# A change to a kernel

A Trainium2 kernel in raw Bass. Each change is traced through the code before it is run; then its result is given, and at the end why.

## The inputs

From the reference program:

~~~python
D_MODEL = 1024
BATCH = 1
SEQ = 256
DEPTH = 1
N_META = 16
D_SSM = D_MODEL // 2
SSM_GROUP = 16
N_SSM_GROUPS = D_SSM // SSM_GROUP
SSM_STATE = 64
D_CONV = D_MODEL // 2
CONV_WIDTH = 31
N_EXPERTS = 32
TOP_K = 4
D_EXPERT = D_MODEL
SWIGLU_LIMIT = 7.0
SWIGLU_ALPHA = 1.702
RMS_EPS = 1e-6
LN_EPS = 1e-5
DT_MIN = 1e-3
DT_MAX = 1e-1
D_IN_PROJ = D_SSM + 2 * D_CONV + 2 * D_MODEL
kernel_name = "hybrid_s5_conformer_moe_block"
~~~

The reference program's inputs, by name, type and shape:

~~~text
x: float32 [1, 256, 1024]
meta_tokens: float32 [16, 1024]
norm_mix_g: float32 [1, 1024]
w_in: float32 [1, 1024, 3584]
ssm_a_re: float32 [1, 32, 64]
ssm_a_im: float32 [1, 32, 64]
ssm_log_dt: float32 [1, 32]
ssm_b_re: float32 [1, 32, 64, 16]
ssm_b_im: float32 [1, 32, 64, 16]
ssm_c_re: float32 [1, 32, 16, 64]
ssm_c_im: float32 [1, 32, 16, 64]
ssm_d: float32 [1, 512]
w_s5_lin: float32 [1, 512, 1024]
w_s5_gate: float32 [1, 512, 1024]
conv_dw_w: float32 [1, 31, 1, 512]
conv_dw_b: float32 [1, 512]
conv_ln_g: float32 [1, 512]
conv_ln_b: float32 [1, 512]
w_conv_out: float32 [1, 512, 1024]
w_out: float32 [1, 1024, 1024]
norm_ffn_g: float32 [1, 1024]
router_w: float32 [1, 1024, 32]
router_b: float32 [1, 32]
w_gate_up: float32 [1, 32, 1024, 2048]
b_gate_up: float32 [1, 32, 2048]
w_down: float32 [1, 32, 1024, 1024]
b_down: float32 [1, 32, 1024]
norm_final_g: float32 [1024]
~~~

## The kernel

This version passes the check below. Parts that the changes do not touch are left out, as marked.

~~~python
from contextlib import ExitStack
import numpy as np
import concourse.bass as bass
from concourse import mybir
F32 = mybir.dt.float32
BF16 = mybir.dt.bfloat16
I32 = mybir.dt.int32
ALU = mybir.AluOpType
ACT = mybir.ActivationFunctionType
AX_X = mybir.AxisListType.X
P = 128
D = 1024
KT = D // P
S = 256
ST = S // P
META = 16
L = S + META
# ... lines 18 to 20 left out
QB = NB // MT
TAPS = 31
# ... lines 23 to 35 stand in the diff
NSLOT = 12
MSLOT = 7
# ... lines 38 to 45 left out
MAGIC = 1.5 * 2.0 ** 23
# ... lines 47 to 49 left out
def build(nc, T, out):
    with ExitStack() as ctx:
        def sb(name, shape, dt=F32):
            return ctx.enter_context(nc.sbuf_tensor(name, shape, dt))
        def sem(name):
            return ctx.enter_context(nc.semaphore(name))
# ... lines 56 to 58 left out
        A_AT = B_AT + KT * L
        ring = sb("ring", [P, A_AT + 4096])
        rY, rG, rB, rA = (ring, Y_AT), (ring, G_AT), (ring, B_AT), (ring, A_AT)
        rC = sb("rC", [P, 4096])
        rD = sb("rD", [P, 3 * QB * L])
        rE = sb("rE", [P, 2 * QB * L])
# ... lines 65 to 70 left out
        def view(r, at, *dims, rows=P, dt=F32):
            n = 1
            for d in dims:
                n *= d
            words = n // 2 if dt == BF16 else n
            if isinstance(r, tuple):
                r, at = r[0], r[1] + at
            v = r[0:rows, at:at + words]
            if dt != F32:
                v = v.bitcast(dt)
            if len(dims) == 2:
                v = v.rearrange("p (a b) -> p a b", b=dims[1])
            if len(dims) == 3:
                v = v.rearrange("p (a b c) -> p a b c", b=dims[1], c=dims[2])
            if len(dims) == 4:
                v = v.rearrange("p (a b c d) -> p a b c d", b=dims[1], c=dims[2], d=dims[3])
            return v
# ... lines 88 to 127 left out
        h2 = view(rX, 0, ST, D)
        gffn = view(rF, 0, D)
        gfin = view(ring, KT * SLOT, D)
        rw = view(rU, 0, KT, EXP)
        rb = view(rU, 256, EXP)
        bgu = view(rA, 0, 2 * D, rows=96)
        bg2 = view(rA, 2048, 2 * D, rows=96, dt=BF16)
        bp = view(rW, 0, 2 * D, rows=96, dt=BF16)
        hf = view(rA, 0, ST, D)
# ... lines 137 to 173 stand in the diff
        ones = sb("ones", [P, P])
        invc = sb("invc", [P, P])
        seg = view(rC, D, 8)
        pidx = sb("pidx", [P, 1])
# ... lines 178 to 189 left out
        ldt = view(rG, 768, 2, rows=NB)
        dts = view(rG, 770, 2, rows=NB)
        xs = view(rG, 780, 6, 16)
        pc = sb("pc", [P, 4, NB])
# ... lines 194 to 210 stand in the diff
        h_tr, h_dve, gmix_in, gmix_tr = sem("h_tr"), sem("h_dve"), sem("gmix_in"), sem("gmix_tr")
        par_tr, par_cols, disc_rows = sem("par_tr"), sem("par_cols"), sem("disc_rows")
# ... lines 213 to 225 left out
        plan_tr, plan_cols, plan_mm, plan_sel, plan = (sem("plan_tr"), sem("plan_cols"), sem("plan_mm"),
                                                       sem("plan_sel"), sem("plan"))
        onehot_ready, gather_mm, xT_ready = sem("onehot_ready"), sem("gather_mm"), sem("xT_ready")
        gu_done, dn_done, g1_ready, sg_ready, act_ready = (sem("gu_done"), sem("dn_done"), sem("g1_ready"),
                                                           sem("sg_ready"), sem("act_ready"))
        wsel_ready, act_tr, sel_tr, actT_ready, selT_ready = (sem("wsel_ready"), sem("act_tr"), sem("sel_tr"),
                                                              sem("actT_ready"), sem("selT_ready"))
        y_ready, scattered, blk_step, l1_ready, m_ready = (sem("y_ready"), sem("scattered"), sem("blk_step"),
                                                           sem("l1_ready"), sem("m_ready"))
        stored, bq_zero, bgu_in, rw_in, bias_parts = (sem("stored"), sem("bq_zero"), sem("bgu_in"), sem("rw_in"),
                                                      sem("bias_parts"))
        result = [sem(f"result{n}") for n in range(ST)]
        gated, rw_ready, h2_tr, wo_mm, final_scale = (sem("gated"), sem("rw_ready"), sem("h2_tr"), sem("wo_mm"),
                                                      sem("final_scale"))
        taps_ready, conv_mm, conv_sb, tap_in, shifts, cw_ready = (sem("taps_ready"), sem("conv_mm"), sem("conv_sb"),
                                                                  sem("tap_in"), sem("shifts"), sem("cw_ready"))
# ... lines 242 to 247 stand in the diff
        wco = T["w_conv_out"][0].rearrange("(k p) n -> p k n", p=P)
        wout = T["w_out"][0].rearrange("(k p) n -> p k n", p=P)
# ... lines 250 to 271 left out
        def used_up(eng, n):
# ... lines 273 to 280 left out
            else:
                eng.wait_ge(wo_mm, 2 * ST)
# ... lines 283 to 295 stand in the diff
            sp.dma_start(xin[0:P, 0, :], T["x"][0, 0:P, :]).then_inc(x_in[0], 16)
            sp.dma_start(xin[0:P, 1, :], T["x"][0, P:S, :]).then_inc(x_in[1], 16)
            def load(n):
                if n >= MSLOT:
                    used_up(sp, n - MSLOT)
                dims = (KT, 256) if n < N_IN else ((MT, 512) if n < N_LOADS - 4 else (2, 1024))
# ... lines 302 to 309 stand in the diff
            for n, (b, c) in enumerate((("ssm_b_re", "ssm_c_re"), ("ssm_b_im", "ssm_c_im"))):
                sp.dma_start(bn[:, n, :, :], T[b][0].rearrange("g p h -> (g p) h").rearrange("(b q) h -> q b h", q=P)
                             ).then_inc(bc_in, 16)
                sp.dma_start(cn[:, n, :, :], T[c][0].rearrange("g h p -> (g h) p").rearrange("(m q) p -> q m p", q=P)
                             ).then_inc(bc_in, 16)
            for name, at, n in (("ssm_d", 8, 4), ("conv_dw_b", 12, 4), ("conv_ln_g", 16, 4), ("conv_ln_b", 20, 4),
                                ("norm_ffn_g", 24, 8)):
                sp.dma_start(rows1[at:at + n, :], T[name].rearrange("o (m p) -> (o m) p", p=P)).then_inc(rows_in, 16)
# ... lines 318 to 335 left out
            sp.dma_start(h2[:, 0, :], T["x"][0, 0:P, :]).then_inc(xres_in, 16)
            sp.dma_start(h2[:, 1, :], T["x"][0, P:S, :]).then_inc(xres_in, 16)
# ... lines 338 to 340 left out
            for c in range(3):
                sp.dma_start(bgu[32 * c:32 * c + 32, :], T["b_gate_up"][0]).then_inc(bgu_in, 16)
            sp.dma_start(rw, T["router_w"][0].rearrange("(k p) e -> p k e", p=P)).then_inc(rw_in, 16)
            sp.dma_start(rb, T["router_b"][0:1, :].to_broadcast([P, EXP])).then_inc(rw_in, 16)
# ... lines 345 to 352 stand in the diff
                for k in (2 * n, 2 * n + 1):
                    if k < KT - 1:
# ... lines 355 to 366 stand in the diff
                first_gu(1, n)
            def used_by(e):
                return sp.value_load(blk_last[0:1, bass.ds(e, 1)], min_val=0, max_val=NBLK - 1)
            def load_gu(e, odd, first, until, last):
                for n in range(first, until):
# ... lines 372 to 380 stand in the diff
                    load_gu(2 * j + odd + 1, 1 - odd, AHEAD, NPAIR, last)
                    load_dn(2 * j + odd + 2, odd, last)
                    load_gu(2 * j + odd + 2, odd, 0, AHEAD, last)
            last = used_by(EXP - 4)
# ... lines 385 to 387 left out
            last = used_by(EXP - 3)
# ... lines 389 to 392 left out
            sp.wait_ge(dn_done, used_by(EXP - 2) * KT + KT)
            sp.dma_start(gfin, T["norm_final_g"].rearrange("(a n) -> a n", a=1).to_broadcast([P, D])
                         ).then_inc(fin_in, 16)
            for c in range(ST):
                sp.wait_ge(result[c], 1)
                sp.dma_start(out[0, c * P:(c + 1) * P, :], h2[:, c, :]).then_inc(stored, 16)
            sp.wait_ge(stored, 16 * ST)
        @block.gpsimd
        def _(pool):
            n = [0]
            def link(ins):
                n[0] += 1
                ins.then_inc(pool_step, 1)
                pool.wait_ge(pool_step, n[0])
            link(nc.gpsimd.memset(ident[:, :], 0.0))
            nc.gpsimd.affine_select(out=ident[:, :], in_=ident[:, :], compare_op=ALU.not_equal, fill=1.0, base=0,
                                    pattern=[[-1, P]], channel_multiplier=1).then_inc(consts, 1)
# ... lines 410 to 416 left out
            link(nc.gpsimd.affine_select(out=seg[:, :], in_=seg[:, :], compare_op=ALU.is_ge, fill=0.0, base=0,
                                         pattern=[[-16, 8]], channel_multiplier=1))
            nc.gpsimd.affine_select(out=seg[:, :], in_=seg[:, :], compare_op=ALU.is_ge, fill=0.0, base=15,
                                    pattern=[[16, 8]], channel_multiplier=-1).then_inc(consts, 1)
# ... lines 421 to 423 left out
            pool.wait_ge(sumsq, 1)
# ... lines 425 to 444 left out
            link(nc.gpsimd.tensor_copy(bp[64:96, :], bgu[64:96, :]))
            nc.gpsimd.engine_nop().then_inc(bias_parts, 1)
            pool.wait_ge(shifts, 16 * MT * SH)
            link(nc.gpsimd.memset(upper, 1.0))
# ... lines 449 to 455 stand in the diff
            link(nc.gpsimd.memset(tri, 1.0))
            nc.gpsimd.affine_select(out=tri, in_=tri, compare_op=ALU.is_ge, fill=0.0, base=0,
# ... lines 458 to 464 stand in the diff
                nc.gpsimd.tensor_tensor(hr[:, c, :], hf[:, c, :], hp[:, 0, c, :], ALU.subtract).then_inc(rest1, 1)
                pool.wait_ge(part2, c + 1)
                nc.gpsimd.tensor_tensor(hp[:, 2, c, :], hr[:, c, :], hp[:, 1, c, :], ALU.subtract).then_inc(parts, 1)
        @block.scalar
        def _(act):
            n = [0]
            def link(ins):
                n[0] += 1
                ins.then_inc(act_step, 1)
                act.wait_ge(act_step, n[0])
            act.dma_start(xin[0:META, 2, :], T["meta_tokens"]).then_inc(x_in[2], 16)
            act.dma_start(ldt, T["ssm_log_dt"].rearrange("o (b g) -> (o b) g", g=2)).then_inc(par_in, 16)
            act.dma_start(arow[:, 2, :], T["ssm_a_re"].rearrange("o (b g) p -> (o b) (g p)", g=2)).then_inc(par_in, 16)
            act.dma_start(arow[:, 3, :], T["ssm_a_im"].rearrange("o (b g) p -> (o b) (g p)", g=2)).then_inc(par_in, 16)
# ... lines 479 to 485 left out
            ins.then_inc(sumsq, 1)
            act.wait_ge(ms_ready, 1)
            nc.scalar.activation(ss[:, 9:12], ss[:, 6:9], ACT.Sqrt).then_inc(root, 1)
# ... lines 489 to 525 left out
            for step, m in PE_ORDER:
# ... lines 527 to 540 left out
                elif step == "gelu":
                    act.wait_ge(centred, 1)
                    nc.scalar.activation(csq, cacc, ACT.Square).then_inc(squared, 1)
# ... lines 544 to 563 left out
            for c in range(ST):
# ... lines 565 to 568 left out
                nc.scalar.activation(hr[:, c, :], h2[:, c, :], ACT.Square, accum_out=ss[:, c:c + 1]).then_inc(sumsq, 1)
                act.wait_ge(ms_ready, 2 + c)
                nc.scalar.activation(ss[:, 9 + c:10 + c], ss[:, 6 + c:7 + c], ACT.Sqrt).then_inc(root, 1)
                act.wait_ge(hf_ready, c + 1)
                nc.scalar.copy(hp[:, 0, c, :], hf[:, c, :]).then_inc(part1, 1)
                act.wait_ge(top1, c + 1)
                nc.scalar.activation(ex[:, c, :], lg[:, c, :], ACT.Exp, bias=rs1[:, c:c + 1]).then_inc(exps, 1)
                act.wait_ge(rest1, c + 1)
                nc.scalar.copy(hp[:, 1, c, :], hr[:, c, :]).then_inc(part2, 1)
# ... lines 578 to 607 stand in the diff
            nc.scalar.activation(h2[:, 0, :], hr[:, 0, :], ACT.Copy, scale=ss[:, 12:13]).then_inc(result[0], 1)
        @block.vector
        def _(dve):
            n = [0]
            def link(ins):
                n[0] += 1
                ins.then_inc(dve_step, 1)
                dve.wait_ge(dve_step, n[0])
# ... lines 616 to 665 left out
            dve.wait_ge(sumsq, 1)
# ... lines 667 to 812 left out
            TT(cp[:, 1, :, :, :], cp[:, 1, :, :, :], cptmp, ALU.subtract).then_inc(cp_ready, 1)
# ... lines 814 to 828 left out
            TT(cacc, cacc, lnt.unsqueeze(1).to_broadcast([P, MT, S]), ALU.mult).then_inc(ln_ready, 1)
# ... lines 830 to 846 left out
            dve.wait_ge(rw_in, 32)
            TT(rw, rw, colp[:, 24:32].unsqueeze(2).to_broadcast([P, KT, EXP]), ALU.mult).then_inc(rw_ready, 1)
# ... lines 849 to 855 stand in the diff
                    part = h2[:, c, 512 * h:512 * h + 512]
                    TT(part, part, ps[:, 4 + 2 * c + h, :], ALU.add).then_inc(h2_ready, 1)
# ... lines 858 to 861 left out
                dve.wait_ge(sumsq, 2 + c)
# ... lines 863 to 870 left out
            def choose(c):
# ... lines 872 to 875 left out
                nc.vector.tensor_scalar(rs1[:, c:c + 1], v8[:, c, 0:1], -1.0, None, ALU.mult).then_inc(top1, 1)
# ... lines 877 to 886 left out
                nc.vector.tensor_copy(maskb[:, c, :], mask[:, c, :]).then_inc(masks, 1)
                link(nc.vector.tensor_scalar(posm[:, c, :], mask[:, c, :], -BIG, BIG, ALU.mult, ALU.add))
            def weigh(c):
                dve.wait_ge(exps, c + 1)
# ... lines 891 to 913 stand in the diff
            link(nc.vector.tensor_scalar(bk[:, 0:1], pmod[:, :], 0.0, None, ALU.is_equal))
            ebias_for(0)
# ... lines 916 to 922 left out
            nc.vector.tensor_scalar(blk_last[:, :], ps[0:1, 2, 64:64 + EXP], -1.0, None, ALU.add)
            dve.wait_ge(plan_mm, 1)
            link(nc.vector.tensor_copy(blk_expert[:, :], ps[0:1, 1, 128:128 + NBC]))
# ... lines 926 to 940 stand in the diff
            link(nc.vector.tensor_copy(blkcol[:, 2:4, :], sel[:, 2:4, :]))
            nc.vector.engine_nop().then_inc(blk_step, 1)
            total = dve.value_load(blk_until[0:1, EXP - 1:EXP], min_val=EXP, max_val=NBLK)
            def one_block(i):
# ... lines 945 to 954 left out
                dve.wait_ge(gu_done, i * KT + 1)
# ... lines 956 to 991 stand in the diff
            for c, rows, at in ((0, P, META), (1, P, META + P), (2, META, 0)):
# ... lines 993 to 998 left out
            nc.tensor.transpose(ps[:, 7, L:L + 8], rows1[0:8, :], ident[0:8, 0:8]).then_inc(gmix_tr, 1)
# ... lines 1000 to 1022 left out
            def parameters():
                pe.wait_ge(rows_in, 16 * 5)
                pe.wait_ge(tap_in, 16 * (TG + 1))
                nc.tensor.transpose(ps[:, 2, 128:160], rows1, ident[0:32, 0:32]).then_inc(par_tr, 1)
                nc.tensor.transpose(ps[:, 2, 0:P], rows2, ident[:, :]).then_inc(par_tr, 1)
            def transposed_bc():
                pe.wait_ge(bc_ready, 8)
                pe.wait_ge(cw_ready, 1)
                for a in range(4):
                    for m in range(MT):
                        nc.tensor.transpose(ps[:, 4 + a, m * P:(m + 1) * P],
                                            bq[:, a, m * QB:(m + 1) * QB, :, :].rearrange("p j g h -> p (j g h)"),
                                            ident[:, :]).then_inc(bc_tr, 1)
# ... lines 1036 to 1040 left out
            def kernels():
                pe.wait_ge(bc_cols, 3)
                for m in range(MT):
                    for lag in range(2):
                        at = (2 * (m % 2) + lag) * P
# ... lines 1046 to 1052 left out
            def chunks_in(m):
# ... lines 1054 to 1058 left out
                for ri in range(2):
                    for t in range(2):
                        for j in range(QB):
                            r = slice(32 * j, 32 * j + 32)
                            ins = nc.tensor.matmul(ps[:, 4 + j, ri * NCK:(ri + 1) * NCK], bT[r, 2 * ri + t, m, :],
                                                   uT[r, m, t, :], start=(t == 0), stop=(t == 1),
                                                   tile_position=(32 * j, 0))
                ins.then_inc(drive_mm, 1)
            def outputs(m):
# ... lines 1068 to 1072 left out
                b, at = 2 + 2 * (m // 2), (m % 2) * S
                nc.tensor.matmul(ps[:, b, at:at + S], kf[:, m, 0, :], uT[:, m, :, MC:], start=True, stop=False,
                                 skip_group_check=True)
                nc.tensor.matmul(ps[:, b, at + SC:at + S], kf[:, m, 1, :], uT[:, m, 0, MC:], start=False, stop=False,
                                 skip_group_check=True)
# ... lines 1078 to 1190 left out
                        if k == 3:
                            logits(0)
# ... lines 1193 to 1203 stand in the diff
            nc.tensor.matmul(ps[:, 1, EXP:2 * EXP], upper, maskb[:, 1, :], start=False, stop=True)
            for c in range(ST):
                ins = nc.tensor.matmul(ps[0:EXP, 3, 0:1], maskb[:, c, :], onesb[:, 0:1], start=(c == 0), stop=(c == 1))
            ins.then_inc(count_mm, 1)
            pe.wait_ge(blocks_ready, 1)
            nb = rs1[0:EXP, 11:12]
            nc.tensor.matmul(ps[0:EXP, 2, 32:33], tri, nb, start=True, stop=True)
# ... lines 1211 to 1218 stand in the diff
                        for part in range(3):
                            ins = nc.tensor.matmul(ps[:, 3, k * BS:(k + 1) * BS], hp[:, part, c, k * P:(k + 1) * P],
                                                   onehot[:, c, :], start=(c == 0 and part == 0),
                                                   stop=(c == 1 and part == 2))
# ... lines 1223 to 1238 stand in the diff
            gather(0, KT).then_inc(gather_mm, 1)
            pe.wait_ge(selT_ready, 1)
# ... lines 1241 to 1247 stand in the diff
                for k in range(PAIR * first, PAIR * until):
                    n = k // PAIR
                    if k % PAIR == 0:
                        if n < AHEAD:
                            pe.wait_ge(gu_in[odd][n], e * 8 + 16 - 8 * odd)
# ... lines 1253 to 1284 stand in the diff
                with pe.If(odd > 0):
                    gate_up(e, 1, 0, AHEAD)
                gate_up(e, 0, AHEAD, NPAIR)
                pe.wait_ge(y_ready, i + 1)
                scatter()
# ... lines 1290 to 1296 stand in the diff
                for c in range(ST):
                    ins = nc.tensor.transpose(ps[:, 1, c * P:(c + 1) * P], wsel[:, c, :], ident[:, :])
                ins.then_inc(sel_tr, 1)
                gather(KT // 2, KT).then_inc(gather_mm, 1)
                pe.wait_ge(actT_ready, i + 1)
                with pe.If(odd < 1):
                    down(e, 0)
                with pe.If(odd > 0):
# ... lines 1305 to 1311 stand in the diff
                            one_block(EXP + turn * TURNS + t)
            pe.wait_ge(y_ready, total + 1)
            pe.wait_ge(selT_ready, total + 1)
# ... lines 1315 to 1332 left out
~~~

## The check

Each version is built for the chip and then run in the instruction-level simulator with its race detector on. The run must end, and the outputs must be finite and agree with the reference within bounds. A version can fail by a data race, a semaphore race, a deadlock, NaN or inf, wrong values, a read of memory that it has not written, or a refusal by the build. The simulator fills memory that was never written with NaN and refuses most reads of bytes that still belong to an earlier tile.

## Change 1, to the kernel above

~~~diff
--- before.py
+++ after.py
@@ -23,13 +23,15 @@
 HALO = TAPS - 1 - META
 EXP = 32
 TOPK = 4
-BS = 64
+BS = 32
+NQ = P // BS
+QW = D // NQ
 NBLK = EXP + (S * TOPK) // BS - 1
-NBC = NBLK + 1
+NBC = NBLK + 2
 PAIR = 2
 NPAIR = KT // PAIR
 AHEAD = 2
-TURNS = 5
+TURNS = 4
 EPS_RMS, EPS_LN = 1e-6, 1e-5
 LIMIT, ALPHA = 7.0, 1.702
 SLOT = 2048
@@ -137,37 +139,37 @@
         hr = view(rA, 2048, ST, D)
         h2T = view(rD, 0, KT, S)
         hp = view(rC, 0, 3, ST, D, dt=BF16)
-        g1 = view(rD, 0, 512)
-        l1 = view(rD, 512, 512)
-        sg = view(rD, 1024, 512)
-        actT = view(rD, 1536, 4, P)
-        ysb = view(rD, 2048, 512)
-        xT = view(rD, 2560, KT, BS)
+        g1 = view(rD, 0, QW)
+        l1 = view(rD, QW, QW)
+        sg = view(rD, 2 * QW, QW)
+        actT = view(rD, 3 * QW, 2, P)
+        ysb = view(rD, 2048, QW)
+        xT = view(rD, 2048 + QW, KT, BS)
         upper = view(rP, MT * CW - P, P, dt=BF16)
         onesb = view(rP, MT * CW - P // 2, P, dt=BF16)
-        slots = view(rE, 1880, 2, BS)
-        blks = view(rE, 2008, NBC)
-        tri = view(rE, 2056, EXP, rows=EXP)
+        slots = view(rE, 1792, NQ, BS)
+        blks = view(rE, 1920, NBC)
+        tri = view(rE, 1988, EXP, rows=EXP)
+        cur = view(rE, 2024, 4)
         onehot = view(rE, 0, ST, BS, dt=BF16)
-        wsel = view(rE, 64, ST, P)
-        selT = view(rE, 320, S)
-        ebias = view(rE, 832, 2, P, dt=BF16)
-        blkcol = view(rE, 960, 4, NBC)
-        bk = view(rE, 1152, NBC)
-        lg = view(rE, 1200, ST, EXP)
-        gt = view(rE, 1264, ST, EXP)
-        eq = view(rE, 1328, ST, EXP)
-        ce = view(rE, 1392, ST, EXP)
-        mask = view(rE, 1456, ST, EXP)
-        ex = view(rE, 1520, ST, EXP)
-        comb = view(rE, 1584, ST, EXP)
-        posm = view(rE, 1648, ST, EXP)
-        maskb = view(rE, 1712, ST, EXP, dt=BF16)
-        cmp = view(rE, 1744, NBC, rows=EXP)
-        off = view(rE, 1792, NBC)
-        v8 = view(rE, 1840, ST, 8)
-        rs1 = view(rE, 1856, 16)
-        cur = view(rE, 1872, 4)
+        wsel = view(rE, 32, ST, P)
+        selT = view(rE, 288, S)
+        ebias = view(rE, 544, BS, dt=BF16)
+        blkcol = view(rE, 560, 4, NBC)
+        bk = view(rE, 820, NBC)
+        lg = view(rE, 888, ST, EXP)
+        gt = view(rE, 952, ST, EXP)
+        eq = view(rE, 1016, ST, EXP)
+        ce = view(rE, 1080, ST, EXP)
+        mask = view(rE, 1144, ST, EXP)
+        ex = view(rE, 1208, ST, EXP)
+        posm = view(rE, 1272, ST, EXP)
+        maskb = view(rE, 1336, ST, EXP, dt=BF16)
+        cmp = view(rE, 1368, NBC, rows=EXP)
+        off = view(rE, 1436, NBC)
+        comb = view(rE, 1504, ST, NQ, EXP)
+        v8 = view(rE, 1760, ST, 8)
+        rs1 = view(rE, 1776, 16)
         pcT = view(rQ, 0, 4, P, rows=EXP)
         nbb = view(rQ, 512, P, rows=EXP)
         ident = sb("ident", [P, P])
@@ -194,17 +196,17 @@
         sp_ = sb("sp_", [P, 16, NB])
         xi = sb("xi", [P, NB], I32)
         ss = sb("ss", [P, 16])
-        blk_expert = sb("blk_expert", [1, NBC], I32)
-        blk_odd = sb("blk_odd", [1, NBC], I32)
-        blk_until = sb("blk_until", [1, EXP], I32)
-        blk_last = sb("blk_last", [1, EXP], I32)
+        blk_expert = view(rD, 2816, NBC, rows=1, dt=I32)
+        blk_odd = view(rD, 2884, NBC, rows=1, dt=I32)
+        blk_until = view(rD, 2952, EXP, rows=1, dt=I32)
+        blk_last = view(rD, 2984, EXP, rows=1, dt=I32)
         ps = ctx.enter_context(nc.psum_tensor("ps", [P, 8, 512], F32))
         x_in = [sem(f"x_in{n}") for n in range(3)]
         par_in, xres_in, late_in = sem("par_in"), sem("xres_in"), sem("late_in")
         slot_in = [sem(f"slot_in{n}") for n in range(MSLOT)]
         gu_even = [sem(f"gu_even{n}") for n in range(NPAIR)]
         gu_in = [gu_even, [sem(f"gu_odd{n}") for n in range(AHEAD)] + gu_even[AHEAD:]]
-        dn_in = [[sem(f"dn_{name}{n}") for n in range(2)] for name in ("even", "odd")]
+        dn_in = [[sem(f"dn_{name}{n}") for n in range(NQ)] for name in ("even", "odd")]
         pool_step, consts, late_consts = sem("pool_step"), sem("consts"), sem("late_consts")
         dve_step, act_step = sem("dve_step"), sem("act_step")
         sumsq, ms_ready, root, rbc_mm = sem("sumsq"), sem("ms_ready"), sem("root"), sem("rbc_mm")
@@ -242,6 +244,7 @@
         scales = sem("scales")
         rows_in, bc_in, cp_ready = sem("rows_in"), sem("bc_in"), sem("cp_ready")
         blocks_ready, pc_tr, bdown_in, fin_in = sem("blocks_ready"), sem("pc_tr"), sem("bdown_in"), sem("fin_in")
+        gained = sem("gained")
         w_in = T["w_in"][0].rearrange("(k p) n -> p k n", p=P)
         s5l = T["w_s5_lin"][0].rearrange("(k p) n -> p k n", p=P)
         s5g = T["w_s5_gate"][0].rearrange("(k p) n -> p k n", p=P)
@@ -283,13 +286,13 @@
         gsl = [[view(ring, n * PAIR * SLOT, PAIR * SLOT) for n in range(NPAIR)] for odd in range(2)]
         gsl[1][0], gsl[1][1] = view(late, 0, PAIR * SLOT), view(early, 0, PAIR * SLOT)
         DN_AT, DN_ODD = KT * SLOT, KT * 1024
-        dsl = [[view(ring, DN_AT + odd * DN_ODD + h * 4096, 4096) for h in range(2)] for odd in range(2)]
+        dsl = [[view(ring, DN_AT + odd * DN_ODD + q * 2048, 2048) for q in range(NQ)] for odd in range(2)]
         def gu_rows(e, n):
             rows = T["w_gate_up"][0, e].rearrange("o (p k) n -> p (o k) n", k=KT)
             return rows[:, PAIR * n:PAIR * n + PAIR, :].rearrange("p k n -> p (k n)")
-        def dn_rows(e, h):
-            rows = T["w_down"][0, e].rearrange("o (h p j) n -> p (o h) (j n)", h=2, j=4)
-            return rows[:, h, :]
+        def dn_rows(e, q):
+            rows = T["w_down"][0, e].rearrange("o (q p j) n -> p (o q) (j n)", q=NQ, j=2)
+            return rows[:, q, :]
         block = ctx.enter_context(nc.Block())
         @block.sync
         def _(sp):
@@ -302,8 +305,8 @@
                 sp.dma_start(slot(n, dims), loads[n]).then_inc(slot_in[n % MSLOT], 16)
             def first_gu(e, n):
                 sp.dma_start(gsl[e][n], gu_rows(slice(e, e + 1), n)).then_inc(gu_in[e][n], 16)
-            def first_dn(e, h):
-                sp.dma_start(dsl[e][h], dn_rows(slice(e, e + 1), h)).then_inc(dn_in[e][h], 16)
+            def first_dn(e, q):
+                sp.dma_start(dsl[e][q], dn_rows(slice(e, e + 1), q)).then_inc(dn_in[e][q], 16)
             sp.dma_start(rows1[0:8, :], T["norm_mix_g"].rearrange("o (m p) -> (o m) p", p=P)).then_inc(gmix_in, 16)
             for n in range(2):
                 load(n)
@@ -345,8 +348,8 @@
             sp.dma_start(gffn, T["norm_ffn_g"][0:1, :].to_broadcast([P, D])).then_inc(late_in, 16)
             sp.wait_ge(conv_mm, MT)
             sp.wait_ge(states, MT)
-            for h in range(2):
-                first_dn(0, h)
+            for q in range(NQ):
+                first_dn(0, q)
             for n in range(N_IN + 5, N_LOADS):
                 load(n)
             for n in (2, 3, 0, 1):
@@ -355,12 +358,14 @@
                         used_up(sp, 3 * MSLOT + k if k < 3 else 2 * MSLOT + k)
                 first_gu(0, n)
             sp.wait_ge(y_ready, 1)
-            for h in range(2):
-                sp.dma_start(ysb[64 * h:64 * h + EXP, :], T["b_down"][0, :, 512 * h:512 * h + 512]).then_inc(bdown_in, 16)
+            for q in range(NQ):
+                sp.dma_start(ysb[BS * q:BS * q + EXP, :], T["b_down"][0, :, QW * q:QW * q + QW]).then_inc(bdown_in, 16)
             sp.wait_ge(wo_mm, 2 * ST)
             first_dn(1, 0)
+            first_dn(1, 1)
             sp.wait_ge(parts, ST)
-            first_dn(1, 1)
+            first_dn(1, 2)
+            first_dn(1, 3)
             sp.wait_ge(plan, 1)
             sp.wait_ge(plan_sel, 1)
             for n in range(AHEAD):
@@ -372,9 +377,9 @@
                     sp.wait_ge(gu_done, last * KT + PAIR * (n + 1))
                     sp.dma_start(gsl[odd][n], gu_rows(bass.ds(e, 1), n)).then_inc(gu_in[odd][n], 16)
             def load_dn(e, odd, last):
-                for h in range(2):
-                    sp.wait_ge(dn_done, last * KT + 4 * (h + 1))
-                    sp.dma_start(dsl[odd][h], dn_rows(bass.ds(e, 1), h)).then_inc(dn_in[odd][h], 16)
+                for q in range(NQ):
+                    sp.wait_ge(dn_done, last * KT + 2 * (q + 1))
+                    sp.dma_start(dsl[odd][q], dn_rows(bass.ds(e, 1), q)).then_inc(dn_in[odd][q], 16)
             with sp.Fori(0, EXP // 2 - 2) as j:
                 for odd in range(2):
                     last = used_by(2 * j + odd)
@@ -449,7 +454,7 @@
             nc.gpsimd.affine_select(out=upper, in_=upper, compare_op=ALU.is_gt, fill=0.0, base=0,
                                     pattern=[[1, P]], channel_multiplier=-1).then_inc(late_consts, 1)
             nc.gpsimd.memset(onesb, 1.0).then_inc(late_consts, 1)
-            nc.gpsimd.iota(slots, pattern=[[0, 2], [1, BS]], base=0, channel_multiplier=0,
+            nc.gpsimd.iota(slots, pattern=[[0, NQ], [1, BS]], base=0, channel_multiplier=0,
                            allow_small_or_imprecise_dtypes=True).then_inc(late_consts, 1)
             nc.gpsimd.iota(blks, pattern=[[1, NBC]], base=0, channel_multiplier=0,
                            allow_small_or_imprecise_dtypes=True).then_inc(late_consts, 1)
@@ -458,7 +463,6 @@
                                     pattern=[[1, EXP]], channel_multiplier=-1).then_inc(late_consts, 1)
             pool.wait_ge(ln_ready, 1)
             nc.gpsimd.memset(ebias, 0.0).then_inc(late_consts, 1)
-            nc.gpsimd.memset(selT, 0.0).then_inc(late_consts, 1)
             nc.gpsimd.memset(ysb, 0.0).then_inc(y_ready, 1)
             for c in range(ST):
                 pool.wait_ge(part1, c + 1)
@@ -578,30 +582,35 @@
                 if c == 0:
                     link(nc.scalar.activation(ss[:, 15:16], ss[:, 14:15], ACT.Sqrt))
             act.wait_ge(gather_mm, 1)
-            nc.scalar.copy(xT, ps[:, 3, :].rearrange("p (k s) -> p k s", s=BS)).then_inc(xT_ready, 1)
+            nc.scalar.copy(xT, ps[:, 3, 0:KT * BS].rearrange("p (k s) -> p k s", s=BS)).then_inc(xT_ready, 1)
             act.wait_ge(plan, 1)
             total = act.value_load(blk_until[0:1, EXP - 1:EXP], min_val=EXP, max_val=NBLK)
             def one_block(i):
                 act.wait_ge(g1_ready, i + 1)
                 nc.scalar.activation(sg, g1, ACT.Sigmoid, scale=ALPHA).then_inc(sg_ready, 1)
                 act.wait_ge(act_tr, i + 1)
-                nc.scalar.copy(actT, ps[:, 0, :].rearrange("p (j s) -> p j s", s=P)).then_inc(actT_ready, 1)
+                nc.scalar.copy(actT, ps[:, 0, 0:2 * P].rearrange("p (j s) -> p j s", s=P)).then_inc(actT_ready, 1)
                 act.wait_ge(gather_mm, i + 2)
-                nc.scalar.copy(xT, ps[:, 3, :].rearrange("p (k s) -> p k s", s=BS)).then_inc(xT_ready, 1)
+                nc.scalar.copy(xT, ps[:, 3, 0:KT * BS].rearrange("p (k s) -> p k s", s=BS)).then_inc(xT_ready, 1)
                 act.wait_ge(dn_done, i * KT + KT)
-                nc.scalar.copy(ysb, ps[:, 2, :]).then_inc(y_ready, 1)
+                nc.scalar.copy(ysb, ps[:, 2, 0:QW]).then_inc(y_ready, 1)
             with act.Fori(0, EXP) as i:
                 one_block(i)
-            with act.Fori(0, (NBLK - EXP) // TURNS) as turn:
+            with act.Fori(0, (NBC - EXP) // TURNS) as turn:
                 with act.If(EXP + turn * TURNS < total):
                     with act.Fori(0, TURNS) as t:
                         with act.If(EXP + turn * TURNS + t < total):
                             one_block(EXP + turn * TURNS + t)
             link(nc.scalar.activation(ss[:, 15:16], ss[:, 14:15], ACT.Sqrt))
-            for c in range(ST):
-                act.wait_ge(scattered, 2 * c + 2)
-                nc.scalar.activation(hf[:, c, :], ps[:, 4 + 2 * c:6 + 2 * c, :].rearrange("p h n -> p (h n)"), ACT.Square,
-                                     accum_out=ss[:, c:c + 1]).then_inc(sumsq, 1)
+            act.wait_ge(scattered, 1)
+            for h in range(2):
+                if h:
+                    act.wait_ge(gained, 1)
+                for c in range(ST):
+                    ins = nc.scalar.activation(hf[:, c, 512 * h:512 * h + 512].rearrange("p (q n) -> p q n", n=QW),
+                                               ps[:, 4 + 2 * h:6 + 2 * h, S * c:S * c + QW], ACT.Square,
+                                               accum_out=ss[:, 2 * h + c:2 * h + c + 1])
+                ins.then_inc(sumsq, 1)
             act.wait_ge(ms_ready, 4)
             nc.scalar.activation(ss[:, 9:11], ss[:, 6:8], ACT.Sqrt).then_inc(root, 1)
             act.wait_ge(final_scale, 1)
@@ -849,7 +858,7 @@
             dve.wait_ge(xres_in, 32)
             dve.wait_ge(late_in, 16)
             dve.wait_ge(bias_parts, 1)
-            dve.wait_ge(late_consts, 7)
+            dve.wait_ge(late_consts, 6)
             def second_norm(c):
                 for h in range(2):
                     dve.wait_ge(wo_mm, 2 * c + h + 1)
@@ -891,23 +900,24 @@
                 link(TT(ex[:, c, :], ex[:, c, :], mask[:, c, :], ALU.mult))
                 link(nc.vector.tensor_reduce(rs1[:, 6 + c:7 + c], ex[:, c, :], AX_X, ALU.add))
                 link(nc.vector.reciprocal(rs1[:, 8 + c:9 + c], rs1[:, 6 + c:7 + c]))
-                link(nc.vector.tensor_scalar(comb[:, c, :], ex[:, c, :], rs1[:, 8 + c:9 + c], None, ALU.mult))
+                link(nc.vector.tensor_scalar(comb[:, c, :, :], ex[:, c:c + 1, :].to_broadcast([P, NQ, EXP]), rs1[:, 8 + c:9 + c],
+                                             None, ALU.mult))
             second_norm(0)
             choose(0)
             weigh(0)
             second_norm(1)
             choose(1)
             def ebias_for(i):
-                return nc.vector.tensor_copy(ebias[:, 0, 0:BS], bk[:, bass.ds(i, 1)].to_broadcast([P, BS]))
+                return nc.vector.tensor_copy(ebias, bk[:, bass.ds(i, 1)].to_broadcast([P, BS]))
             def onehot_for():
                 for c in range(ST):
                     ins = nc.vector.tensor_scalar(onehot[:, c, :], slots[:, 0, :], cur[:, c:c + 1], None, ALU.is_equal)
                 return ins
             dve.wait_ge(count_mm, 1)
             cnt, nb = ps[0:EXP, 3, 0:1], rs1[0:EXP, 11:12]
-            link(nc.vector.tensor_scalar(nb, cnt, float(BS), 1.0, ALU.is_gt, ALU.add))
-            for b in range(2, S // BS):
-                link(nc.vector.scalar_tensor_tensor(nb, cnt, float(BS * b), nb, ALU.is_gt, ALU.add))
+            link(nc.vector.tensor_scalar(nb, cnt, 1.0 / BS, 0.5 - 0.5 / BS, ALU.mult, ALU.add))
+            link(nc.vector.tensor_scalar(nb, nb, MAGIC, None, ALU.add))
+            link(nc.vector.tensor_scalar(nb, nb, -MAGIC, 1.0, ALU.add, ALU.max))
             nc.vector.engine_nop().then_inc(blocks_ready, 1)
             link(TT(posm, posm, ps[:, 1, 0:ST * EXP].rearrange("p (c e) -> p c e", e=EXP), ALU.add))
             nc.vector.tensor_copy(cur[:, 0:2], posm[:, :, 0])
@@ -926,15 +936,14 @@
             link(nc.vector.tensor_scalar(blk_odd[:, :], blk_expert[:, :], 1, None, ALU.bitwise_and))
             nc.vector.engine_nop().then_inc(plan, 1)
             link(nc.vector.tensor_scalar(bk, ps[:, 1, 128:128 + NBC], pmod[:, :], None, ALU.is_equal))
-            link(TT(off, blks, ps[:, 1, 192:192 + NBC], ALU.subtract))
+            link(TT(off, blks, ps[:, 1, 200:200 + NBC], ALU.subtract))
             link(nc.vector.tensor_scalar(off, off, float(BS), None, ALU.mult))
             weigh(1)
             nc.vector.engine_nop().then_inc(pos_ready, 1)
-            nc.vector.tensor_copy(cur[:, 2:4], comb[:, :, 0])
+            nc.vector.tensor_copy(cur[:, 2:4], comb[:, :, 0, 0])
             dve.wait_ge(pc_tr, 1)
             link(nc.vector.tensor_copy(pcT, ps[0:EXP, 2, :].rearrange("p (a t) -> p a t", t=P)))
-            nc.vector.tensor_copy(selT[0:EXP, :], ps[0:EXP, 2, S:2 * S])
-            nc.vector.tensor_copy(selT[64:64 + EXP, :], ps[0:EXP, 2, S:2 * S]).then_inc(selT_ready, 1)
+            nc.vector.tensor_copy(selT, ps[:, 2, S:2 * S]).then_inc(selT_ready, 1)
             dve.wait_ge(plan_sel, 1)
             sel = ps[:, 2, 0:4 * NBC].rearrange("p (a b) -> p a b", b=NBC)
             link(TT(blkcol[:, 0:2, :], sel[:, 0:2, :], off.unsqueeze(1).to_broadcast([P, 2, NBC]), ALU.subtract))
@@ -956,36 +965,43 @@
                 ebias_for(i + 1)
                 onehot_for().then_inc(onehot_ready, 1)
                 dve.wait_ge(gu_done, i * KT + KT)
-                nc.vector.tensor_scalar(g1, ps[:, 0, :], LIMIT, None, ALU.min).then_inc(g1_ready, 1)
-                nc.vector.tensor_scalar(l1, ps[:, 1, :], LIMIT, -LIMIT, ALU.min, ALU.max).then_inc(l1_ready, 1)
+                nc.vector.tensor_scalar(g1, ps[:, 0, 0:QW], LIMIT, None, ALU.min).then_inc(g1_ready, 1)
+                nc.vector.tensor_scalar(l1, ps[:, 1, 0:QW], LIMIT, -LIMIT, ALU.min, ALU.max).then_inc(l1_ready, 1)
                 dve.wait_ge(g1_ready, i + 1)
                 dve.wait_ge(l1_ready, i + 1)
                 nc.vector.scalar_tensor_tensor(l1, l1, 1.0, g1, ALU.add, ALU.mult).then_inc(m_ready, 1)
                 dve.wait_ge(m_ready, i + 1)
                 dve.wait_ge(sg_ready, i + 1)
-                nc.vector.tensor_tensor(g1.rearrange("p (j n) -> p n j", j=4), l1.rearrange("p (n j) -> p n j", j=4),
-                                        sg.rearrange("p (n j) -> p n j", j=4), ALU.mult).then_inc(act_ready, 1)
+                nc.vector.tensor_tensor(g1.rearrange("p (j n) -> p n j", j=2), l1.rearrange("p (n j) -> p n j", j=2),
+                                        sg.rearrange("p (n j) -> p n j", j=2), ALU.mult).then_inc(act_ready, 1)
                 dve.wait_ge(sel_tr, i + 1)
                 nc.vector.tensor_copy(selT, ps[:, 1, 0:S]).then_inc(selT_ready, 1)
             with dve.Fori(0, EXP) as i:
                 one_block(i)
-            with dve.Fori(0, (NBLK - EXP) // TURNS) as turn:
+            with dve.Fori(0, (NBC - EXP) // TURNS) as turn:
                 with dve.If(EXP + turn * TURNS < total):
                     with dve.Fori(0, TURNS) as t:
                         with dve.If(EXP + turn * TURNS + t < total):
                             one_block(EXP + turn * TURNS + t)
-            dve.wait_ge(sumsq, 4)
+            dve.wait_ge(scattered, 1)
             dve.wait_ge(fin_in, 16)
-            TT(hr[:, 0, :], ps[:, 4:6, :].rearrange("p h n -> p (h n)"), gfin, ALU.mult)
+            for h in (1, 0):
+                if h == 0:
+                    dve.wait_ge(sumsq, 4)
+                for c in range(ST):
+                    ins = TT(hr[:, c, 512 * h:512 * h + 512].rearrange("p (q n) -> p q n", n=QW),
+                             ps[:, 4 + 2 * h:6 + 2 * h, S * c:S * c + QW],
+                             gfin[:, 512 * h:512 * h + 512].rearrange("p (q n) -> p q n", n=QW), ALU.mult)
+                if h:
+                    ins.then_inc(gained, 1)
             dve.wait_ge(sumsq, 5)
+            link(TT(ss[:, 0:2], ss[:, 0:2], ss[:, 2:4], ALU.add))
             nc.vector.tensor_scalar(ss[:, 6:8], ss[:, 0:2], 1.0 / D, EPS_RMS, ALU.mult, ALU.add).then_inc(ms_ready, 1)
-            TT(hr[:, 1, 0:512], ps[:, 6, :], gfin[:, 0:512], ALU.mult)
             dve.wait_ge(root, 4)
             dve.wait_ge(ms_ready, 4)
             rsqrt(0, 2)
             nc.vector.engine_nop().then_inc(final_scale, 1)
-            nc.vector.scalar_tensor_tensor(h2[:, 1, 512:], ps[:, 7, :], ss[:, 13:14], gfin[:, 512:], ALU.mult, ALU.mult)
-            nc.vector.tensor_scalar(h2[:, 1, 0:512], hr[:, 1, 0:512], ss[:, 13:14], None, ALU.mult).then_inc(result[1], 1)
+            nc.vector.tensor_scalar(h2[:, 1, :], hr[:, 1, :], ss[:, 13:14], None, ALU.mult).then_inc(result[1], 1)
         @block.tensor
         def _(pe):
             pe.wait_ge(consts, 7)
@@ -1193,11 +1209,12 @@
             residual_cols(1)
             logits(1)
             def residual(c):
-                for h in range(2):
-                    nc.tensor.matmul(ps[:, 4 + 2 * c + h, :], ident[:, :], h2[:, c, 512 * h:512 * h + 512], start=True,
+                for q in range(NQ):
+                    nc.tensor.matmul(ps[:, 4 + q, S * c:S * c + QW], ident[:, :], h2[:, c, QW * q:QW * q + QW], start=(c == 0),
                                      stop=False, skip_group_check=True)
             residual(0)
-            pe.wait_ge(late_consts, 7)
+            residual(1)
+            pe.wait_ge(late_consts, 6)
             pe.wait_ge(masks, 2)
             nc.tensor.matmul(ps[:, 1, 0:EXP], upper, maskb[:, 0, :], start=True, stop=True)
             nc.tensor.matmul(ps[:, 1, EXP:2 * EXP], onesb, maskb[:, 0, :], start=True, stop=False)
@@ -1211,8 +1228,7 @@
             nc.tensor.matmul(ps[0:1, 2, 64:64 + EXP], nb, tri, start=True, stop=True).then_inc(plan_tr, 1)
             pe.wait_ge(plan_cols, 1)
             nc.tensor.matmul(ps[:, 1, 128:128 + NBC], ones[0:EXP, :], cmp, start=True, stop=True)
-            nc.tensor.matmul(ps[:, 1, 192:192 + NBC], nbb, cmp, start=True, stop=True).then_inc(plan_mm, 1)
-            residual(1)
+            nc.tensor.matmul(ps[:, 1, 200:200 + NBC], nbb, cmp, start=True, stop=True).then_inc(plan_mm, 1)
             def gather(first, until):
                 for k in range(first, until):
                     for c in range(ST):
@@ -1223,16 +1239,17 @@
                 return ins
             def scatter(last=False):
                 for c in range(ST):
-                    for h in range(2):
-                        ins = nc.tensor.matmul(ps[:, 4 + 2 * c + h, :], selT[64 * h:64 * h + 64, c * P:(c + 1) * P],
-                                               ysb[64 * h:64 * h + 64, :], start=False, stop=False,
-                                               skip_group_check=True, tile_position=(64 * h, 0))
-                        if last:
-                            ins.then_inc(scattered, 1)
+                    for q in range(NQ):
+                        ins = nc.tensor.matmul(ps[:, 4 + q, S * c:S * c + QW],
+                                               selT[BS * q:BS * q + BS, c * P:(c + 1) * P], ysb[BS * q:BS * q + BS, :],
+                                               start=False, stop=False, skip_group_check=True, tile_position=(BS * q, 0))
+                if last:
+                    ins.then_inc(scattered, 1)
             pe.wait_ge(pos_ready, 1)
-            for a, t in enumerate((posm, comb)):
-                for c in range(ST):
-                    ins = nc.tensor.transpose(ps[0:EXP, 2, (2 * a + c) * P:(2 * a + c + 1) * P], t[:, c, :], ident[:, :])
+            for c in range(ST):
+                nc.tensor.transpose(ps[0:EXP, 2, c * P:c * P + P], posm[:, c, :], ident[:, :])
+                ins = nc.tensor.transpose(ps[:, 2, S + c * P:S + c * P + P], comb[:, c, :, :].rearrange("p q e -> p (q e)"),
+                                          ident[:, :])
             ins.then_inc(pc_tr, 1)
             pe.wait_ge(parts, 2)
             pe.wait_ge(onehot_ready, 1)
@@ -1241,7 +1258,7 @@
             for a in range(4):
                 ins = nc.tensor.matmul(ps[:, 2, a * NBC:(a + 1) * NBC], pcT[:, a, :], bk[0:EXP, :], start=True, stop=True)
             ins.then_inc(plan_sel, 1)
-            pe.wait_ge(bdown_in, 32)
+            pe.wait_ge(bdown_in, 16 * NQ)
             pe.wait_ge(plan, 1)
             total = pe.value_load(blk_until[0:1, EXP - 1:EXP], min_val=EXP, max_val=NBLK)
             def gate_up(e, odd, first, until):
@@ -1253,32 +1270,32 @@
                         else:
                             pe.wait_ge(gu_in[0][n], e * 16 + 16)
                     for a in range(2):
-                        for h in range(2):
-                            at = (k % PAIR) * SLOT + a * D + 512 * h
-                            ins = nc.tensor.matmul(ps[64 * h:64 * h + 64, a, :], xT[:, k, :], gsl[odd][n][:, at:at + 512],
+                        for q in range(NQ):
+                            at = (k % PAIR) * SLOT + a * D + QW * q
+                            ins = nc.tensor.matmul(ps[BS * q:BS * q + BS, a, 0:QW], xT[:, k, :], gsl[odd][n][:, at:at + QW],
                                                    start=False, stop=(k == KT - 1), skip_group_check=True,
-                                                   tile_position=(0, 64 * h))
+                                                   tile_position=(0, BS * q))
                     ins.then_inc(gu_done, 1)
             def down(e, odd):
                 for k in range(KT):
-                    if k % 4 == 0:
-                        pe.wait_ge(dn_in[odd][k // 4], e * 8 + 16 - 8 * odd)
-                    for h in range(2):
-                        at = (k % 4) * 1024 + 512 * h
-                        ins = nc.tensor.matmul(ps[64 * h:64 * h + 64, 2, :],
-                                               actT[:, k % 4, 64 * (k // 4):64 * (k // 4) + 64],
-                                               dsl[odd][k // 4][:, at:at + 512], start=(k == 0), stop=(k == KT - 1),
-                                               skip_group_check=True, tile_position=(0, 64 * h))
+                    if k % 2 == 0:
+                        pe.wait_ge(dn_in[odd][k // 2], e * 8 + 16 - 8 * odd)
+                    for q in range(NQ):
+                        at = (k % 2) * D + QW * q
+                        ins = nc.tensor.matmul(ps[BS * q:BS * q + BS, 2, 0:QW],
+                                               actT[:, k % 2, BS * (k // 2):BS * (k // 2) + BS],
+                                               dsl[odd][k // 2][:, at:at + QW], start=(k == 0), stop=(k == KT - 1),
+                                               skip_group_check=True, tile_position=(0, BS * q))
                     ins.then_inc(dn_done, 1)
             def one_block(i):
                 e = pe.value_load(blk_expert[0:1, bass.ds(i, 1)], min_val=0, max_val=EXP)
                 odd = pe.value_load(blk_odd[0:1, bass.ds(i, 1)], min_val=0, max_val=1)
                 pe.wait_ge(selT_ready, i + 1)
                 for a in range(2):
-                    for h in range(2):
-                        nc.tensor.matmul(ps[64 * h:64 * h + 64, a, :], ebias[0:96, 0, 0:BS],
-                                         bp[:, a * D + 512 * h:a * D + 512 * h + 512], start=True, stop=False,
-                                         skip_group_check=True, tile_position=(0, 64 * h))
+                    for q in range(NQ):
+                        nc.tensor.matmul(ps[BS * q:BS * q + BS, a, 0:QW], ebias[0:96, :],
+                                         bp[:, a * D + QW * q:a * D + QW * q + QW], start=True, stop=False,
+                                         skip_group_check=True, tile_position=(0, BS * q))
                 pe.wait_ge(xT_ready, i + 1)
                 with pe.If(odd < 1):
                     gate_up(e, 0, 0, AHEAD)
@@ -1290,7 +1307,7 @@
                 pe.wait_ge(onehot_ready, i + 2)
                 gather(0, KT // 2)
                 pe.wait_ge(act_ready, i + 1)
-                for j in range(4):
+                for j in range(2):
                     ins = nc.tensor.transpose(ps[:, 0, j * P:(j + 1) * P], g1[:, j * P:(j + 1) * P], ident[:, :])
                 ins.then_inc(act_tr, 1)
                 pe.wait_ge(wsel_ready, i + 1)
@@ -1305,7 +1322,7 @@
                     down(e, 1)
             with pe.Fori(0, EXP) as i:
                 one_block(i)
-            with pe.Fori(0, (NBLK - EXP) // TURNS) as turn:
+            with pe.Fori(0, (NBC - EXP) // TURNS) as turn:
                 with pe.If(EXP + turn * TURNS < total):
                     with pe.Fori(0, TURNS) as t:
                         with pe.If(EXP + turn * TURNS + t < total):
~~~

### Trace

1. Hunks in order, no judgement.
- Constants: BS=32, NQ=4, QW=256, NBLK=32+32-1=63, NBC=65, TURNS=4.
- Views: rD (g1, l1, sg, actT, ysb, xT) and rE are re-laid; comb gains an NQ axis; ebias is one row of BS.
- blk_expert, blk_odd, blk_until, blk_last move into rD. dn_in has 4 semaphores per parity; `gained` is new.
- SP: dsl/dn_rows in four quarters, b_down in four DMAs, dn waits by 2.
- Pool: slots is NQ×BS; the selT memset goes.
- ACT: copies narrowed, turns, final squares per half.
- DVE: late_consts 6, comb broadcast, nb by rounding, off from column 200, selT whole, final gain order.
- PE: residual/scatter per quarter, residual(1) moved up, comb transposes, column tiles of 32.

2. Do the rE views overlap? onehot 0–32, wsel 32–288, selT 288–544, ebias 544–560, blkcol 4·65=260 to 820, bk to 885, lg 888 and five more of 64 to 1272, posm to 1336, maskb to 1368, cmp to 1433, off 1436–1501, comb 2·4·32=256 to 1760, v8 to 1776, rs1 to 1792, slots to 1920, blks to 1985, tri 1988–2020, cur 2024–2028. D_SSM gives 32 groups, two per block, so NB=16, QB=4, L=272 and rE is 2176 words. They are disjoint and fit.

3. Are early Pool writes safe? ebias at 544–560 falls in old selT 320–576, which Pool cleared after the same `ln_ready` wait. slots now starts at 1792, where 1880 was the lowest early write; the words 1792–1880 are newly written after `shifts`. The earlier users of rE are in lines left out, so this one stays open on the page.

4. rD: g1 0–256, l1 –512, sg –768, actT –1024, ysb 2048–2304, xT 2304–2560, blk_expert 2816–2881, blk_odd 2884–2949, blk_until 2952–2984, blk_last 2984–3016, of 3264. h2T ends at 2048. The blk rows are written by DVE after plan_mm, later than Pool's own ysb memset in rD; readers wait on `plan`. xT no longer reaches 2816, so the registers are not overwritten.

5. Block counts. nb = cnt/32 + 0.484375, rounded through MAGIC: cnt 0 gives 0 then max 1; 1 gives 0.5156→1; 32 gives 1.484→1; 33 gives 1.5156→2; 256 gives 8.484→8. That is the ceiling. The total is at most 32+31=63. Extra turns: 33//4=8, covering blocks 32–63, and the If stops at total. Index i+1 reaches 63, below 65.

6. Plan PSUM: bank 1 holds 0:64, 128:193, 200:265, disjoint. In bank 2, plan_sel writes 0:260 and so touches columns 256–259 of the comb transpose. Is that read first? DVE links pcT, then copies selT with `selT_ready`; PE has `pe.wait_ge(selT_ready, 1)` before those matmuls. Ordered.

7. selT without a memset: the comb transpose has 4·32=128 columns, so `ps[:, 2, S:2 * S]` is written on all 128 partitions and the copy fills selT. Rows 32q+e hold comb of expert e. ysb rows 32q+e receive b_down[e, 256q:256q+256]; PE waits 64 on bdown_in. The first scatter thus adds the weighted down bias. pcT a=2,3 reads rows 0–31, the first copy. `cur[:, 2:4]` from comb[:, :, 0, 0] is the same value as before.

8. late_consts: upper, onesb, slots, blks, tri, ebias make 6; both waits are 6 and no selT increment remains.

9. Weight layout. dn_rows: row = 256q+2p+j at partition p, 2048 words per slot. gate_up puts feature 256q+n at ps[32q+s, a, n]. The DVE product writes g1[j·128+n] from feature 2n+j; the transpose puts 256q+2n+j at actT[n, j, 32q+s]. down with k=5: slot 2, j=1, actT[:, 1, 64:96], features 512+2p+1, matching slot 2 row j=1. Good for k=0 and 7 likewise. Down output feature 256q+n goes to ysb[32q+s, n].

10. PSUM accumulation in blocks: bias start=True is per quadrant q, its own bank × quadrant; the Trainium skill's PSUM page states that the clear covers only the written quadrants, so the four groups do not clear each other. Tiles (0,32q), q up to 3, match the output partitions; fp32 outputs are 256 wide. In down, start only at k==0 per quadrant.

11. Scatter: bank 4+q is always written by row tile 32q, for both c. Different row tiles never share a bank in the scatter; the same page says that they must not access one bank at the same time. Destination column S·c+n of bank 4+q is feature 256q+n.

12. residual: c=0 start=True clears the bits of the full bank, c=1 start=False then overwrites columns 256:512. Order is c=0 then c=1, so correct. Does it run too early? It now writes banks 6 and 7 straight after logits(1), where DVE's second_norm(1) reads wo. logits(1) follows residual_cols(1), which consumes h2 of c=1, produced by those reads (`h2_ready`). Their exact waits and the bank of logits are in lines left out; data flow supports the order for the wo reads, and nothing printed puts the logits in 6 or 7.

13. Down-slot semaphores: slot q is used by k=2q,2q+1, so release is last·8+2(q+1), as coded. Waits e·8+16-8·odd: e=0:16, e=2:32, e=1:16, e=31:256. One DMA of 16 per slot and expert; correct. The odd slots q0,q1 begin at ring 24576 and 26624, the old first half, after wo_mm; q2,q3 after parts, the old second half. Dependencies kept.

14. One block's waits: gu_done 8 per block, dn_done 8, sel_tr, act_tr one each, unchanged. actT copy 0:256 covers two transposes; xT copy covers 8·32=256 written columns of bank 3. ebias is rewritten only after gu_done i·8+1, past the bias matmuls.

15. Tail. `scattered` gets one increment on the last scatter matmul; the skill states that matmuls complete in program order, so all four banks are done. ACT reads banks 4,5 while DVE reads 6,7 (h=1). ACT's h=1 waits gained, given after DVE's second read; DVE's h=0 waits sumsq 4, given by ACT's h=0. The banks swap without collision and neither wait is circular. sumsq: 1, then 2 and 3, then 4 and 5. ss[:, 0:4] get the four sums; DVE adds 2:4 into 0:2 under link after sumsq 5. ms_ready and root reach 4.

16. Do hf and hr overwrite live weights? They lie over odd slots 2 and 3, whose matmuls precede the last scatter; ACT and DVE both wait `scattered`. hr has four TT writes; later linked DVE instructions stand between them and the final readers, and final_scale follows. Each TT takes one PSUM input, which is legal. h2[:, 1, :] is now one instruction with result[1].

17. comb's tensor_scalar broadcasts [P,1,32] to [P,4,32] against an equal output; a step of 0 on an input is a plain read pattern. wsel's own writer is left out; slots still flattens to 128 columns, which is what it needs.

18. Weighing: every printed count, layout and order agrees. The riskiest accesses are the early write of slots at rE 1792 and the first writes to banks 6,7, the latter supported by the h2 dependency ahead of logits(1). The remaining doubt is in unseen lines, where a data race would be the first alternative. The forecast is that the version passes.

Verdict before the run: it passes the check (chance of passing: 83 in 100).

### Result

The version passed the check. It also gave the right result on a Trainium2 chip.

## Why change 1 passed

A near version failed with a data race:

~~~text
PsumBankConflict: PSUM bank conflict (core 0): PE WRITE(ps) and the earlier PE WRITE(ps) both use PSUM bank 6, partitions 0-31, and nothing orders them: the earlier instruction is PE instruction #874 and engine PE is only synchronized with PE instructions through #795. PSUM collision: two Tensor Engine matmuls from different row tiles (stationary operands at SBUF partitions 32 and 0, tiling mode 32x128) write the same PSUM bank quadrant (partitions 0-127 and 0-127) without ordering. The PE array runs different row tiles of one tiling mode concurrently; on trn2 this is NRT error 1004 (PSUM_COLLISION) at 4 or more fp32 columns per matmul and silently wrong sums at 1-2 columns.
[cut]
~~~

From that version to this one (the hunks that bear on the fault; 2 others are left out):

~~~diff
--- before.py
+++ after.py
@@ -602,8 +603,13 @@
                             one_block(EXP + turn * TURNS + t)
             link(nc.scalar.activation(ss[:, 15:16], ss[:, 14:15], ACT.Sqrt))
-            for c in range(ST):
-                act.wait_ge(scattered, c + 1)
-                nc.scalar.activation(hf[:, c, :], ps[:, 4 + 2 * c:6 + 2 * c, :].rearrange("p h n -> p (h n)"), ACT.Square,
-                                     accum_out=ss[:, c:c + 1]).then_inc(sumsq, 1)
+            act.wait_ge(scattered, 1)
+            for h in range(2):
+                if h:
+                    act.wait_ge(gained, 1)
+                for c in range(ST):
+                    ins = nc.scalar.activation(hf[:, c, 512 * h:512 * h + 512].rearrange("p (q n) -> p q n", n=QW),
+                                               ps[:, 4 + 2 * h:6 + 2 * h, S * c:S * c + QW], ACT.Square,
+                                               accum_out=ss[:, 2 * h + c:2 * h + c + 1])
+                ins.then_inc(sumsq, 1)
             act.wait_ge(ms_ready, 4)
             nc.scalar.activation(ss[:, 9:11], ss[:, 6:8], ACT.Sqrt).then_inc(root, 1)
@@ -978,16 +984,23 @@
                         with dve.If(EXP + turn * TURNS + t < total):
                             one_block(EXP + turn * TURNS + t)
-            dve.wait_ge(sumsq, 4)
+            dve.wait_ge(scattered, 1)
             dve.wait_ge(fin_in, 16)
-            TT(hr[:, 0, :], ps[:, 4:6, :].rearrange("p h n -> p (h n)"), gfin, ALU.mult)
+            for h in (1, 0):
+                if h == 0:
+                    dve.wait_ge(sumsq, 4)
+                for c in range(ST):
+                    ins = TT(hr[:, c, 512 * h:512 * h + 512].rearrange("p (q n) -> p q n", n=QW),
+                             ps[:, 4 + 2 * h:6 + 2 * h, S * c:S * c + QW],
+                             gfin[:, 512 * h:512 * h + 512].rearrange("p (q n) -> p q n", n=QW), ALU.mult)
+                if h:
+                    ins.then_inc(gained, 1)
             dve.wait_ge(sumsq, 5)
+            link(TT(ss[:, 0:2], ss[:, 0:2], ss[:, 2:4], ALU.add))
             nc.vector.tensor_scalar(ss[:, 6:8], ss[:, 0:2], 1.0 / D, EPS_RMS, ALU.mult, ALU.add).then_inc(ms_ready, 1)
-            TT(hr[:, 1, 0:512], ps[:, 6, :], gfin[:, 0:512], ALU.mult)
             dve.wait_ge(root, 4)
             dve.wait_ge(ms_ready, 4)
             rsqrt(0, 2)
             nc.vector.engine_nop().then_inc(final_scale, 1)
-            nc.vector.scalar_tensor_tensor(h2[:, 1, 512:], ps[:, 7, :], ss[:, 13:14], gfin[:, 512:], ALU.mult, ALU.mult)
-            nc.vector.tensor_scalar(h2[:, 1, 0:512], hr[:, 1, 0:512], ss[:, 13:14], None, ALU.mult).then_inc(result[1], 1)
+            nc.vector.tensor_scalar(h2[:, 1, :], hr[:, 1, :], ss[:, 13:14], None, ALU.mult).then_inc(result[1], 1)
         @block.tensor
         def _(pe):
@@ -1197,8 +1210,9 @@
             logits(1)
             def residual(c):
-                for h in range(2):
-                    nc.tensor.matmul(ps[:, 4 + 2 * c + h, :], ident[:, :], h2[:, c, 512 * h:512 * h + 512], start=True,
+                for q in range(NQ):
+                    nc.tensor.matmul(ps[:, 4 + q, S * c:S * c + QW], ident[:, :], h2[:, c, QW * q:QW * q + QW], start=(c == 0),
                                      stop=False, skip_group_check=True)
             residual(0)
+            residual(1)
             pe.wait_ge(late_consts, 6)
             pe.wait_ge(masks, 2)
@@ -1226,11 +1239,11 @@
                 return ins
             def scatter(last=False):
-                for n in range(2 * NQ):
-                    c, q = (n // 2 + n // 4) % 2, 2 * (n % 2) + (n // 2) % 2
-                    ins = nc.tensor.matmul(ps[:, 4 + 2 * c + q // 2, QW * (q % 2):QW * (q % 2) + QW],
-                                           selT[BS * q:BS * q + BS, c * P:(c + 1) * P], ysb[BS * q:BS * q + BS, :],
-                                           start=False, stop=False, skip_group_check=True, tile_position=(BS * q, 0))
-                    if last and n in (5, 7):
-                        ins.then_inc(scattered, 1)
+                for c in range(ST):
+                    for q in range(NQ):
+                        ins = nc.tensor.matmul(ps[:, 4 + q, S * c:S * c + QW],
+                                               selT[BS * q:BS * q + BS, c * P:(c + 1) * P], ysb[BS * q:BS * q + BS, :],
+                                               start=False, stop=False, skip_group_check=True, tile_position=(BS * q, 0))
+                if last:
+                    ins.then_inc(scattered, 1)
             pe.wait_ge(pos_ready, 1)
             for c in range(ST):
~~~

The place most easily broken is the scatter. Splitting a block into four 32-row quarters makes four row tiles, `tile_position=(BS * q, 0)`, and the skill's PSUM page says that different row tiles must not write one PSUM bank at the same time.

The line that keeps this right is `ps[:, 4 + q, S * c:S * c + QW]`: the bank depends on q alone, so row tile 32q always writes bank 4+q, and the two token halves c take columns 0–255 and 256–511.

The near version wrote `ps[:, 4 + 2 * c + q // 2, QW * (q % 2):QW * (q % 2) + QW]`. There bank 6 is c=1 with q=0 and q=1, that is, row tiles 0 and 32. The message names bank 6 and stationary operands at partitions 32 and 0, which is that pair; its reordering by n only put distance between such writes, not order.

The bank layout forces the rest. `start=(c == 0)` lets the first half clear the bank and the second overwrite. Each bank now holds both halves, so the ending works by pairs of banks: ACT squares 4 and 5 while DVE reads 6 and 7, and `gained` with `sumsq` swaps them.

The trace in hindsight. The forecast was right. Step 11 decided it, with step 12 for the clearing order and step 15 for the readers' swap of banks.

One sentence of step 4 is false: not all blk rows are written after `plan_mm`, since the write of `blk_last` stands before `dve.wait_ge(plan_mm, 1)`. This does no harm, because `blk_last` lies at rD 2984–3016, clear of ysb at 2048–2304, and its readers on SP still wait on `plan`. Recounted: the re-laid rE views end at 2028, the block total is at most 63, in the scatter bank 4+q takes no row tile but 32q, and sumsq goes 1, 2, 3, 4, 5.

Steps 3, 12 and 17 rested on left-out lines: the earlier users of rE, the waits in residual_cols and the bank of the logits, and wsel's writer. The pass settles for the simulator that the early write of `slots` and the earlier `residual(1)` meet no race there. Step 18 ranked those two as riskiest; the near version's failure lay in the scatter's banks, which step 11 had already closed.

To carry over. When a matmul that accumulates in PSUM is cut into more row tiles, list for each bank × quadrant the row tiles of one tiling mode that write it; where no wait or explicit drain orders those writes, they should all come from one row tile, since issue order between different row tiles does not prevent a collision.
